# A change to a kernel

A Trainium2 kernel in raw Bass. Each change is traced through the code before it is run; then its result is given, and at the end why.

## The inputs

From the reference program:

~~~python
D_MODEL = 2048
BATCH = 1
SEQ = 256
DEPTH = 1
GRID_W = 64
CTX_LEN = 256
MIX_WIDTH = D_MODEL
DA_HEADS = 8
DA_QK_DIM = 64
DA_V_DIM = 2 * DA_QK_DIM
DA_WIDTH = DA_HEADS * DA_V_DIM
NA_HEADS = 8
NA_HEAD_DIM = 128
NA_WIDTH = NA_HEADS * NA_HEAD_DIM
NA_WIN_ROWS = 8
NA_WIN_COLS = 16
Q_BLOCK = 128
ROPE_BASE = 10000.0
NORM_EPS = 1e-6
SUBLN_EPS = 1e-5
IN_COLS = 4 * DA_WIDTH + 4 * NA_WIDTH
NA_OFF = 4 * DA_WIDTH
CHUNK = 64
D_MIX = D_MODEL
D_CONV = D_MIX // 2
D_MLSTM = D_MIX - D_CONV
CONV_K = 3
M_HEADS = 8
M_HEAD_DIM = D_MLSTM // M_HEADS
D_IN = 3 * D_CONV + 4 * D_MLSTM + 2 * M_HEADS
PEER_HEADS = 8
N_KEYS = 128
N_EXPERTS = N_KEYS * N_KEYS
PEER_TOPK = 16
PEER_QDIM = 256
PEER_HALF = PEER_QDIM // 2
PEER_BLOCK = 128
ALPHA = (2 * DEPTH) ** 0.25
BETA = (8 * DEPTH) ** -0.25
LN_EPS = 1e-5
_drawn_inputs = setup_inputs
def setup_inputs(seed=0):
    out = dict(first_inputs(seed))
    for name, value in second_inputs(seed + 1).items():
        if name != "x":
            out[name + "_2"] = value
    return out
def setup_inputs(seed=0):
    import zlib
    import numpy as np
    out = dict(_drawn_inputs(seed))
    spreads = {}
    factors = {'norm_g': 8.0,
     'b_mod': 3.572,
     'lam_q1': 8.0,
     'lam_k1': 8.0,
     'lam_q2': 3.851,
     'lam_k2': 8.0,
     'subln_g': 8.0,
     'rpb': 8.0,
     'ln_in_b_2': 4.67,
     'conv_b_2': 8.0,
     'mh_norm_g_2': 5.159,
     'ln1_b_2': 5.065,
     'ln2_b_2': 5.616}
    for name, (base, spread) in spreads.items():
        noise = np.random.default_rng([zlib.crc32(name.encode()), seed]).standard_normal(out[name].shape)
        drawn = base * np.exp(spread * noise) if base else spread * noise
        out[name] = __import__('jax').numpy.asarray(drawn.astype(out[name].dtype))
    for name, factor in factors.items():
        out[name] = (out[name] * factor).astype(out[name].dtype)
    return out
~~~

## The kernel

This version passes the check below. Parts that the changes do not touch are left out, as marked.

~~~python
import concourse.bass as bass
from concourse import mybir
from contextlib import ExitStack, contextmanager
T = 256
D = 2048
P = 128
KT = D // P
TT = T // P
WA = 1024
HEADS = 8
SLAB = 1024
LAMBDA_INIT = 0.2
# ... lines 13 to 17 left out
NRAW = 4
C_IDENT, C_ONES, C_TRI, C_IOTA = 0, 128, 256, 384
# ... lines 20 to 26 left out
def peer_block_kernel(nc, io):
# ... lines 28 to 51 left out
    with ctx:
        def keep(name, shape, dt=F):
            return ctx.enter_context(nc.sbuf_tensor(name, shape, dt))
        raw = keep("raw", [P, NRAW, SLAB])
# ... lines 56 to 66 left out
        def pairs(eng, before, body, items=2 * HEADS):
# ... lines 68 to 83 left out
        def load_slabs(sp, src, base, first, last):
            def one(reg, off):
# ... lines 86 to 89 left out
                sp.dma_start(raw[:, off % NRAW, :], src(src_at)).then_inc(raw_ready[off % NRAW], 16)
# ... lines 91 to 97 left out
        def round_slab(act, reg, m):
            raw_wait(act, (reg, m))
            for x, half in enumerate(HALVES):
                act.wait_ge(multiplied, halves(reg, m) + (x + 1))
                act.activation(w_hi[m % 2][:, half], raw[:, m % NRAW, half], ACT.Copy).then_inc(hi_ready, 1)
        def split_slab(dve, reg, m):
            for x, half in enumerate(HALVES):
                dve.wait_ge(hi_ready, halves(reg, m) + (x + 1))
                dve.tensor_tensor(w_lo[m % 2][:, half], raw[:, m % NRAW, half], w_hi[m % 2][:, half].bitcast(F),
# ... lines 107 to 133 left out
        PS = ctx.enter_context(nc.psum_tensor("PS", [P, 8, 512], F))
        cst = keep("cst", [P, C_KEEP])
        ident = cst[:, C_IDENT:C_IDENT + P]
# ... lines 137 to 177 left out
        def transpose_z(pe, src, b, z_tr, from_act, from_dve):
            if b >= 4:
                pe.wait_ge(from_dve if b % 2 else from_act, b // 2 - 1)
            for k in range(2):
                for t in range(TT):
                    last = pe.transpose(PS[:, BANKS[b % 4], (2 * k + t) * P:(2 * k + t + 1) * P],
                                        src[:, t, (2 * b + k) * P:(2 * b + k + 1) * P], ident)
# ... lines 185 to 220 left out
        def head_act(act, y, g, x_hi, m, z_tr, from_act, from_dve, head_hi, parted):
            def hi(b):
                act.wait_ge(from_dve if b % 2 else from_act, b // 2 + 1)
                act.activation(x_hi[:, 2 * b:2 * b + 2, :], y[:, b % 4, :, :], ACT.Copy).then_inc(head_hi, 1)
# ... lines 225 to 261 left out
                        c = slice(k * 512, (k + 1) * 512)
                        last = mm3(pe, outs[t], (x_hi[:, kk, tok], x_lo[:, kk, tok]), (w_hi[n % 2][:, c], w_lo[n % 2][:, c]),
                                   False, kk == KT - 1)
                        if t:
                            last.then_inc(multiplied, 1)
                if t == 0:
                    last.then_inc(first_tile, 1)
        def scale_of(dve, step, t):
            step(dve.reciprocal(mv[:, t, 4:5], mv[:, t, 3:4]))
            return dve.scalar_tensor_tensor(mv[:, t, 6:7], mv[:, t, 0:1], -1.0, mv[:, t, 4:5], ALU.mult, ALU.mult)
        def z_act(act, to, t, cols):
            act.activation(to[:, t, cols], h_buf[:, t, cols], ACT.Identity, bias=mv[:, t, 6:7], scale=mv[:, t, 4:5])
        def z_dve(dve, to, t, cols):
            dve.tensor_scalar(to[:, t, cols], h_buf[:, t, cols], mv[:, t, 4:5], mv[:, t, 6:7], ALU.mult, ALU.add)
        def finish_piece(dve, hz, n, par, par_in, made):
            x, t, c = n // 8, n // 4 % 2, n % 4
            if n == 0:
                dve.wait_ge(par_in[0], par_in[1])
            if n == 8:
                dve.wait_ge(made, 8)
            piece = hz[:, t, c * 512:(c + 1) * 512]
            dve.tensor_tensor(piece, piece, par[x][:, c * 512:(c + 1) * 512], (ALU.mult, ALU.add)[x]).then_inc(made, 1)
        h_buf = nc.alloc_sbuf_tensor_at("h_buf", [P, TT, D], F, offset=H_OFFSET)
        stats = keep("stats", [P, TT, 4, 6])
        mv = keep("mv", [P, TT, 8])
        lnc = keep("lnc", [P, 4, KT])
        with ExitStack() as first:
            def buf(name, shape, dt=F, where=first):
                return where.enter_context(nc.sbuf_tensor(name, shape, dt))
            csta = buf("csta", [P, C_ALL - C_KEEP])
            perm = csta[:, C_PERM - C_KEEP:C_PERM - C_KEEP + P]
            cos_t = csta[:, C_COS - C_KEEP:C_COS - C_KEEP + T]
            sin_t = csta[:, C_SIN - C_KEEP:C_SIN - C_KEEP + T]
            na_mask = csta[:, C_NAMASK - C_KEEP:C_NAMASK - C_KEEP + 64]
            gateT = buf("gateT", [P, KT])
            csilu = buf("csilu", [P, KT, 2])
            cc = nc.alloc_sbuf_tensor_at("cc", [P, KT, 2, P // 2], F, offset=H_OFFSET)
            bm = buf("bm", [P, 48 + KT])
            lam = buf("lam", [P, 8])
            o_a = buf("o_a", [P, TT, WA])
            o_b = buf("o_b", [P, TT, WA])
            ss = buf("ss", [P, 3, HEADS, TT])
            sub_g = buf("sub_g", [P, P])
            late = first.enter_context(ExitStack())
            x_at = nc.sbuf_base
            x_hi = buf("x_hi", [P, KT, 2 * T], R, late)
            x_lo = buf("x_lo", [P, KT, 2 * T], R, late)
            with ExitStack() as ph:
                xs = buf("xs", [P, 4, D], F, ph)
                xT = buf("xT", [P, KT, 2 * T], F, ph)
                junk = xT[:, 4:8, :].rearrange("p a b -> p (a b)")
                cin = buf("cin", [P, KT, 2], F, ph)
                cex = buf("cex", [P, KT, 2], F, ph)
                lamv = buf("lamv", [P, 4, 64], F, ph)
                lamp = buf("lamp", [P, 2, 64], F, ph)
                ms = buf("ms", [P, 4, 4], F, ph)
                mk = buf("mk", [P, KT, 2, 2], F, ph)
                ab = buf("ab", [P, KT, 2], F, ph)
                c_hi = buf("c_hi", [P, KT, 2], R, ph)
                c_lo = buf("c_lo", [P, KT, 2], R, ph)
                pick2 = buf("pick2", [P, 2], F, ph)
                srow = buf("srow", [P, 512], F, ph)
                c_rows = nc.alloc_sbuf_tensor_at("c_rows", [P, KT, 4, P // 4], R, offset=H_OFFSET + KT * P * 4)
                x_in = [sem(f"x_in{i}") for i in range(4)]
                c_in = sem("c_in")
                exp_c, silu_c, rows_c, sq, rms_asked, rms_given, normed, tr, tr_out, tr_outv, lam_asked, lam_given = (
                    sem(n) for n in ("exp_c", "silu_c", "rows_c", "sq", "rms_asked", "rms_given", "normed", "tr", "tr_out", "tr_outv",
                                     "lam_asked", "lam_given"))
                shift_hi, shift_lo, shift_mm, shift_row, shift_tr, shifted, scale_mm, scaled, affine, x_round = (
                    sem(n) for n in ("shift_hi", "shift_lo", "shift_mm", "shift_row", "shift_tr", "shifted", "scale_mm", "scaled",
                                     "affine", "x_round"))
                N_EACH = N_MOD // 2
                def shift_place(i):
                    return i if i < 8 else 8 + 2 * (i - 8) + 1
                def scale_place(i):
                    return 8 + 2 * i if i < N_EACH - 8 else N_EACH + i
                def place_free(sp, n):
                    for i in range(N_EACH):
                        if shift_place(i) == n:
                            sp.wait_ge(shift_lo, 2 * i + 2)
# ... lines 342 to 347 stand in the diff
                    @blk.sync
                    def _(sp):
                        sp.dma_start(cin[:, :, :], io["c_cols"]).then_inc(c_in, 16)
                        for n in range(N_MOD):
                            if n >= NRAW:
                                place_free(sp, n - NRAW)
                            sp.dma_start(raw[:, n % NRAW, :], src_mod(n)).then_inc(raw_ready[n % NRAW], 16)
                        for n in range(NRAW):
                            place_free(sp, N_MOD - NRAW + n)
                            sp.dma_start(raw[:, n, :], src_a(n)).then_inc(raw_ready[n], 16)
                    @blk.gpsimd
                    def _(pool):
                        clear_last_stage(pool)
                        small_load(pool, cst[:, :], io["consts"][:, 0:C_KEEP])
                        small_load(pool, csta[:, :], io["consts"][:, C_KEEP:C_ALL])
                        small_load(pool, bm[:, :], io["mod_cols"])
                        small_load(pool, lamv[:, :, :].rearrange("p a b -> p (a b)"), bcast(io["lam_in"]))
                        with loop(pool, KT - 2) as k:
                            pool.wait_ge(x_round, k + 1)
                            pool.tensor_tensor(x_lo[:, k, :], xT[:, k, :], x_hi[:, k, :].bitcast(F), ALU.subtract)
                    @blk.scalar
                    def _(act):
                        for t in range(4):
                            act.dma_start(xs[:, t, :], io["x" if t < 2 else "ctx"][(t % 2) * P:(t % 2 + 1) * P, :])\
                               .then_inc(x_in[t], 16)
                        act.wait_ge(c_in, 16)
                        act.activation(cex[:, :, :], cin[:, :, :], ACT.Exp, scale=-1.0).then_inc(exp_c, 1)
                        act.sem_inc(hi_ready, 2 * N_MOD)
                        def square(t):
                            act.wait_ge(x_in[t], 16)
                            if t:
                                act.wait_ge(sq, t)
                            act.activation(junk[:, :], xs[:, t, :], ACT.Square, accum_out=ms[:, t, 0:1]).then_inc(sq, 1)
                        def shift_round(i):
                            m = shift_place(i)
                            raw_wait(act, (None, m))
                            for x, half in enumerate(HALVES):
                                if i >= 2:
                                    act.wait_ge(shift_mm, 2 * (i - 2) + x + 1)
                                act.activation(w_hi[i % 2][:, half], raw[:, m % NRAW, half], ACT.Copy).then_inc(shift_hi, 1)
                        def rounded(k):
                            act.wait_ge(affine, k + 1)
                            act.activation(x_hi[:, k, :], xT[:, k, :], ACT.Copy).then_inc(x_round, 1)
                        square(0)
                        for i in range(8):
                            shift_round(i)
                            if i in (1, 3, 5):
                                square((i + 1) // 2)
                        for t in range(4):
                            act.wait_ge(rms_asked, t + 1)
                            act.activation(ms[:, t, 2:3], ms[:, t, 1:2], ACT.Sqrt).then_inc(rms_given, 1)
                        for p in range(N_EACH - 8):
                            shift_round(8 + p)
                            if p % 8 == 0:
                                act.wait_ge(shift_mm, 2 * (p + 8))
                                if p:
                                    act.wait_ge(shift_tr, p // 8)
                                act.activation(srow[:, :], PS[:, 6 + p // 8 % 2, :], ACT.Copy).then_inc(shift_row, 1)
                            for k in turns_at(p - 1):
                                if k % 2 == 0:
                                    act.wait_ge(tr, k + 1)
                                    act.activation(xT[:, k, :], PS[:, k % 4, :], ACT.Copy).then_inc(tr_out, 1)
                            if p % 2 == 1 and p >= 5:
                                rounded((p - 5) // 2)
                        act.wait_ge(shift_mm, 2 * N_EACH)
                        act.wait_ge(shift_tr, 3)
                        act.activation(srow[:, :], PS[:, 7, :], ACT.Copy).then_inc(shift_row, 1)
                        act.wait_ge(lam_asked, 1)
                        act.activation(lam[:, 2:4], lam[:, 0:2], ACT.Exp).then_inc(lam_given, 1)
                        for k in range((N_EACH - 8 - 5) // 2 + 1, KT):
                            if k == KT - 1:
                                act.wait_ge(shift_mm, 2 * N_EACH)
                                round_slab(act, None, base["a"])
                            rounded(k)
                    @blk.vector
                    def _(dve):
                        step = chain(dve, "dve0")
                        dve.wait_ge(exp_c, 1)
                        step(dve.tensor_scalar(cex[:, :, :], cex[:, :, :], 1.0, None, ALU.add))
                        step(dve.reciprocal(cex[:, :, :], cex[:, :, :]))
                        step(dve.tensor_tensor(csilu[:, :, :], cin[:, :, :], cex[:, :, :], ALU.mult))
                        step(dve.tensor_copy(c_hi[:, :, :], csilu[:, :, :]))
                        step(dve.tensor_tensor(c_lo[:, :, :], csilu[:, :, :], c_hi[:, :, :].bitcast(F), ALU.subtract))
                        for a, part in enumerate((c_hi, c_lo)):
                            i = dve.tensor_copy(c_rows[:, :, 2 * a:2 * a + 2, :],
                                                part[:, :, :].bitcast(F)[:, :, :, None].broadcast_to([P, KT, 2, P // 4]))
                        i.then_inc(rows_c, 1)
                        dve.tensor_copy(cc[:, :, :, :], csilu[:, :, :, None].broadcast_to([P, KT, 2, P // 2])).then_inc(silu_c, 1)
                        def shift_split(i):
                            m = shift_place(i)
                            for x, half in enumerate(HALVES):
                                dve.wait_ge(shift_hi, 2 * i + x + 1)
                                dve.tensor_tensor(w_lo[i % 2][:, half], raw[:, m % NRAW, half], w_hi[i % 2][:, half].bitcast(F),
                                                  ALU.subtract).then_inc(shift_lo, 1)
                        def ask(t):
                            dve.wait_ge(sq, t + 1)
                            dve.tensor_scalar(ms[:, t, 1:2], ms[:, t, 0:1], 1.0 / D, 1e-6, ALU.mult, ALU.add)\
                               .then_inc(rms_asked, 1)
                        biases = bm[:, 0:2 * KT].rearrange("p (a k) -> p k a", a=2)
                        def shifts(c):
                            dve.wait_ge(shift_tr, c + 1)
                            four = slice(4 * c, 4 * c + 4)
                            dve.tensor_tensor(mk[:, four, 0, :], PS[:, 6 + c % 2, 0:8].rearrange("p (k w) -> p k w", w=2),
# ... lines 451 to 457 stand in the diff
                            step(dve.scalar_tensor_tensor(ab[:, k, :], mk[:, k, 1, :], 1.0,
                                                          bm[:, 48 + k:49 + k].broadcast_to([P, 2]), ALU.add, ALU.mult))
                            dve.wait_ge(shifted, k // 4 + 1)
                            if k % 2 == 0:
                                dve.wait_ge(tr_out, k // 2 + 1)
                            else:
                                dve.wait_ge(tr_outv, k // 2 + 1)
                            for w in range(2):
                                part = xT[:, k, w * T:(w + 1) * T]
                                i = dve.tensor_scalar(part, part, ab[:, k, w:w + 1], mk[:, k, 0, w:w + 1], ALU.mult, ALU.add)
                            i.then_inc(affine, 1)
                        for i in range(8):
                            shift_split(i)
                            if i in (0, 2, 4, 6):
                                ask(i // 2)
                        for t in range(4):
                            dve.wait_ge(rms_given, t + 1)
                            step(dve.reciprocal(ms[:, t, 3:4], ms[:, t, 2:3]))
                            dve.tensor_scalar(xs[:, t, :], xs[:, t, :], ms[:, t, 3:4], None, ALU.mult).then_inc(normed, 1)
# ... lines 477 to 482 stand in the diff
                            for k in turns_at(p - 1):
# ... lines 484 to 491 stand in the diff
                            if k == KT - 4:
                                shifts(3)
                                dve.wait_ge(lam_given, 1)
                                step(dve.tensor_tensor(lam[:, 4:5], lam[:, 3:4], lam[:, 2:3], ALU.subtract))
                                dve.tensor_scalar(lam[:, 7:8], lam[:, 4:5], -LAMBDA_INIT, None, ALU.add)
                            modulate(k)
                            if k == KT - 2:
                                dve.sem_inc(lo_ready, 2 * N_MOD)
                                split_slab(dve, None, base["a"])
                        for k in range(KT - 2, KT):
                            dve.wait_ge(x_round, k + 1)
                            dve.tensor_tensor(x_lo[:, k, :], xT[:, k, :], x_hi[:, k, :].bitcast(F), ALU.subtract)
                    @blk.tensor
                    def _(pe):
                        pe.sem_inc(multiplied, 4 + 2 * N_MOD)
                        pe.wait_ge(rows_c, 1)
                        def shift(i):
                            for k in range(2):
                                pe.wait_ge(shift_lo, 2 * i + k + 1)
                                if i % 8 == 0 and k == 0 and i >= 16:
                                    pe.wait_ge(shifted, i // 8 - 1)
                                col = slice(k * 512, (k + 1) * 512)
                                kk = 2 * (i % 8) + k
                                rows = c_rows[:, kk, :, :].rearrange("p w c -> p (w c)")
                                pe.matmul(PS[:, 6 + i // 8 % 2, :], rows, w_hi[i % 2][:, col], start=(kk == 0), stop=False)
                                pe.matmul(PS[:, 6 + i // 8 % 2, :], rows, w_lo[i % 2][:, col], start=False, stop=(kk == KT - 1))\
                                    .then_inc(shift_mm, 1)
                        def turn_rows(c):
                            pe.wait_ge(shift_row, c + 1)
                            pe.wait_ge(small, 64)
                            for b in range(4):
                                last = pe.matmul(PS[:, 6 + c % 2, 2 * b:2 * b + 2], srow[:, b * P:(b + 1) * P], pick2[:, :],
                                                 start=True, stop=True)
# ... lines 525 to 536 stand in the diff
                        for i in range(8):
                            shift(i)
                        pe.wait_ge(silu_c, 1)
                        for p in range(N_EACH):
                            scale(p)
                            if p < N_EACH - 8:
                                shift(8 + p)
                            if p % 8 == 0:
                                turn_rows(p // 8)
                            for k in turns_at(p):
                                if k >= 4:
                                    pe.wait_ge(tr_out if k % 2 == 0 else tr_outv, k // 2 - 1)
                                for t in range(4):
                                    if k == 0:
                                        pe.wait_ge(normed, t + 1)
                                    last = pe.transpose(PS[:, k % 4, t * P:(t + 1) * P], xs[:, t, k * P:(k + 1) * P], ident)
                                last.then_inc(tr, 1)
            def weigh_a(dve, step, g, mean, root):
                part = (1.0 - LAMBDA_INIT) ** 2
                if g == 0:
                    dve.tensor_scalar(ss[:, 1, :, :], ss[:, 0, :, :], 1.0 / P / part, 1e-5 / part, ALU.mult, ALU.add)\
                       .then_inc(mean, 1)
                if 1 <= g < 5:
                    g3 = o_b[:, (g - 1) // 2, (g - 1) % 2 * 512:((g - 1) % 2 + 1) * 512].rearrange("p (h c) -> p h c", c=P)
                    step(dve.tensor_tensor(g3, g3, sub_g[:, None, :].broadcast_to([P, 4, P]), ALU.mult))
                if g == 5:
                    dve.wait_ge(root, 1)
                    step(dve.reciprocal(ss[:, 2, :, :], ss[:, 0, :, :]))
                if 6 <= g < 6 + HEADS:
                    for t in range(TT):
                        at = slice((g - 6) * P, (g - 5) * P)
                        dve.scalar_tensor_tensor(o_a[:, t, at], o_a[:, t, at], ss[:, 2, g - 6, t:t + 1], o_b[:, t, at],
                                                 ALU.mult, ALU.mult)
            def mask_bias(dve, n):
                if n == 0:
                    dve.wait_ge(bias_in, 64)
                b = bias[:, n // HEADS, n % HEADS, :].rearrange("p (r c) -> p r c", c=64)
                dve.tensor_tensor(b, b, na_mask[:, None, :].broadcast_to([P, 4, 64]), ALU.add)
            def project(half_name, q_sb, k_sb, v_sb, g_sb, rope, nxt, ph, more_loads):
                n = half_name
                m0 = base[n]
                src = src_a if n == "a" else src_b
                acc_free, copied, permuted, perm_free, mean, root = (
                    sem(f"{x}_{n}") for x in ("acc_free", "copied", "permuted", "perm_free", "mean", "root"))
                if rope:
                    staged = buf(f"staged_{n}", [P, 2, T], F, ph)
                    roped = buf(f"roped_{n}", [P, 2, 2, T], F, ph)
                else:
                    diag = o_b[:, 0, 0:512].rearrange("p (b c) -> p b c", b=4)
                    diag_made, gate_mm, gate_out = (sem(x) for x in ("diag_made", "gate_mm", "gate_out"))
                with stage() as blk:
                    @blk.sync
                    def _(sp):
                        load_slabs(sp, src, base[n], NRAW, N_WIN_A)
                        load_slabs(sp, nxt[0], nxt[1], 0, NRAW)
                    @blk.gpsimd
                    def _(pool):
                        clear_last_stage(pool)
                        more_loads(pool)
                    @blk.scalar
                    def _(act):
                        act.sem_inc(acc_free, 2)
                        for part, dst, width in ((0, q_sb, T), (1, k_sb, 2 * T)):
                            m1 = m0 + 16 * part
                            with loop(act, HEADS, 2) as j:
                                for u in range(2):
                                    round_slab(act, j * 2, m1 + 2 * u + 1)
                                    round_slab(act, j * 2, m1 + 2 * u + 2)
                                    wait_multiplied(act, j * 2, m1 + 2 * u + 2)
                                    if not rope:
                                        act.activation(dst[:, j + u, :], PS[:, u, 0:width], ACT.Copy).then_inc(acc_free, 1)
                                        continue
                                    act.wait_ge(perm_free, j + (8 * part + u + 1))
                                    if part:
                                        act.activation(dst[:, j + u, T:2 * T], PS[:, u, T:2 * T], ACT.Copy)
                                    act.activation(staged[:, u, :], PS[:, u, 0:T], ACT.Copy).then_inc(acc_free, 1)
                        for part, dst, nt in ((2, v_sb, 4), (3, g_sb, 2)):
                            for c in range(2):
                                m1 = m0 + 16 * part + 8 * c
                                for g in range(8):
                                    if n == "b" or m1 + g + 1 < m0 + N_WIN_A:
                                        round_slab(act, None, m1 + g + 1)
                                    if n == "b" and (part, c, g) == (2, 0, 2):
                                        act.wait_ge(mean, 1)
                                        act.activation(ss[:, 0, :, :], ss[:, 1, :, :], ACT.Sqrt).then_inc(root, 1)
                                    gq = (8 * c + g) // 2 - 1
                                    if n == "b" and part == 3 and g % 2 == 0 and 0 <= gq < 4:
                                        act.wait_ge(gate_mm, gq + 1)
                                        act.activation(gate_b[:, gq * 512:(gq + 1) * 512], PS[:, 6 + gq % 2, :], ACT.Copy)\
                                           .then_inc(gate_out, 1)
                                wait_multiplied(act, None, m1 + 8)
                                for t in range(nt):
                                    i = act.activation(dst[:, t, c * 512:(c + 1) * 512], PS[:, 4 * ((c + 1) % 2) + t, :],
                                                       ACT.Copy if part == 2 else ACT.Silu)
                                i.then_inc(copied, 1)
                    @blk.vector
                    def _(dve):
                        if rope:
                            dve.sem_inc(perm_free, 2)
# ... lines 636 to 649 left out
                        for g in range(32 if n == "b" else 31):
                            split_slab(dve, None, m0 + 32 + g + 1)
                            if n == "b":
# ... lines 653 to 655 left out
                                if 16 <= g < 24 and g % 2 == 0:
# ... lines 657 to 659 left out
                                    for b in range(4):
                                        i = dve.tensor_scalar(diag[:, b, :], ident, gateT[:, 4 * gq + b:4 * gq + b + 1], None, ALU.mult)
# ... lines 662 to 696 left out
            def attend_a(q_sb, k_sb, v_sb, g_sb, ph):
# ... lines 698 to 710 left out
                with stage() as blk:
# ... lines 712 to 730 left out
                    def _(pe):
# ... lines 732 to 752 left out
                        def gate_slab(reg, n, half):
# ... lines 754 to 757 left out
                            for j in range(8):
                                last = pe.matmul(PS[:, 5 + 2 * (n % 2), 0:P], raw[:, (2 * n + half) % NRAW, j * P:(j + 1) * P],
# ... lines 760 to 762 left out
                        def item(reg, e):
                            t = e % 2
                            pe.wait_ge(attn, past(reg, e + 1, 2))
                            for c in range(4):
                                last = pe.transpose(PS[:, 4, c * P:(c + 1) * P], at_[:, t, c * P:(c + 1) * P], ident)
# ... lines 768 to 821 left out
                    def _(act):
# ... lines 823 to 829 left out
                        def item(reg, e):
                            t = e % 2
                            act.wait_ge(attnT, past(reg, e + 1, 2))
                            act.activation(atT[:, t, :], PS[:, 4, :], ACT.Copy).then_inc(attnT_sb, 1)
# ... lines 834 to 839 left out
                            act.activation(o_a[:, t, feats], PS[:, 6, 0:P], ACT.Copy).then_inc(o_out, 1)
# ... lines 841 to 849 left out
            def attend_b(q_sb, k_sb, v_sb, g_sb, bias, ph):
# ... lines 851 to 858 left out
                with stage() as blk:
# ... lines 860 to 871 left out
                    def _(pe):
# ... lines 873 to 886 left out
                        def item(reg, e):
                            t = e % 2
                            pe.wait_ge(exps, past(reg, e + 1, 2))
                            for c in range(4):
                                last = pe.transpose(PS[:, 4 + t, c * P:(c + 1) * P], at_[:, t, c * P:(c + 1) * P], ident)
# ... lines 892 to 924 left out
                    def _(act):
# ... lines 926 to 931 left out
                        def item(reg, e):
                            t = e % 2
                            act.wait_ge(attnT, past(reg, e + 1, 2))
                            act.activation(atT[:, t, :], PS[:, 4 + t, :], ACT.Copy).then_inc(attnT_sb, 1)
# ... lines 936 to 939 left out
                            act.activation(o_b[:, t, feats], PS[:, 6 + t, 0:P], ACT.Copy,
# ... lines 941 to 983 left out
            with ExitStack() as ph:
# ... lines 985 to 991 left out
                tr, rnd, cp, ob_gated, xin, gated, resid, squared, asked, given, weighted, scaled, first_tile, padded = (
                    sem(x + "_1") for x in ("tr", "rnd", "cp", "ob_gated", "xin", "gated", "resid",
                                            "squared", "asked", "given", "weighted", "scaled", "first_tile", "padded"))
                m0 = base["out"]
                with stage() as blk:
# ... lines 997 to 1009 left out
                    def _(pe):
                        both = [o_a, o_b]
                        def turn(b):
# ... lines 1013 to 1015 left out
                            for k in range(2):
                                for t in range(TT):
                                    kk = 2 * b + k
                                    src = both[kk // 8][:, t, (kk % 8) * P:(kk % 8 + 1) * P]
                                    last = pe.transpose(PS[:, b % 4, (2 * k + t) * P:(2 * k + t + 1) * P], src, ident)
# ... lines 1021 to 1035 left out
                    def _(act):
                        def turned(b):
                            act.wait_ge(tr, b + 1)
                            act.activation(oc_hi[:, 2 * b:2 * b + 2, :], PS[:, b % 4, :].rearrange("p (k t) -> p k t", k=2),
                                           ACT.Copy).then_inc(rnd, 1)
# ... lines 1041 to 1061 left out
                        act.wait_ge(scaled, 1)
# ... lines 1063 to 1066 left out
                        act.wait_ge(scaled, 2)
                        z_act(act, h_buf, 1, slice(D // 2, D))
                    @blk.vector
                    def _(dve):
# ... lines 1071 to 1137 left out
                        scale_of(dve, step, 0).then_inc(scaled, 1)
# ... lines 1139 to 1142 left out
                        scale_of(dve, step, 1).then_inc(scaled, 1)
                        dve.wait_ge(scaled, 2)
# ... lines 1145 to 1190 left out
        (a_copied, c_copied, zed, conved, mixed_hi, mixed, scores, tri, exps, wts, nums, num_sb, hms, asked_c, given_c, recip_c,
         scaled, tr_c, rnd_c, cp_c) = (
            sem(x + "_3") for x in ("a_copied", "c_copied", "zed", "conved", "mixed_hi", "mixed", "scores", "tri", "exps", "wts",
                                    "nums", "num_sb", "hms", "asked_c", "given_c", "recip_c", "scaled", "tr_c", "rnd_c", "cp_c"))
# ... lines 1195 to 1202 left out
        with stage() as blk:
# ... lines 1204 to 1232 left out
            def _(pe):
# ... lines 1234 to 1256 left out
                for c in range(4):
                    if c >= 2:
                        pe.wait_ge(vo_free, c - 1)
                    for g in range(8):
                        token_slab(pe, [PS[:, 2 * (c % 2) + t, :] for t in range(TT)], None, m0 + 32 + 8 * c + g, g, h_hi, h_lo)
                        if (c, g) == (0, 4):
                            pe.wait_ge(g_dve, 1)
                            pe.wait_ge(acc_free, 2 * HEADS + 2)
                            for a in range(2):
                                for t in range(TT):
                                    last = pe.transpose(PS[0:HEADS, 7, a * T + t * P:a * T + (t + 1) * P], lg[:, t, 4 * a, :], ident)
# ... lines 1268 to 1309 left out
                for i, (c, g) in enumerate(OUT2):
# ... lines 1311 to 1325 left out
                    if i in (8, 10):
                        pe.wait_ge(scaled, 2 * HEADS)
                        pe.wait_ge(c_copied, HEADS)
                        pe.wait_ge(zed, HEADS)
                        for b in range(i - 8, i - 6):
                            if b >= 2:
                                pe.wait_ge(cp_c, b - 1)
                            for k in range(2):
                                for t in range(TT):
                                    last = pe.transpose(PS[:, 6 + b % 2, (2 * k + t) * P:(2 * k + t + 1) * P],
                                                        hm[:, t, 2 * b + k, :], ident)
                            last.then_inc(tr_c, 1)
            @blk.scalar
            def _(act):
                head_act(act, y_in, 0, h_hi, m0, z_tr, from_act, from_dve, head_hi, parted)
                act.sem_inc(acc_free, 2)
                def query_key(reg, dst, n, part, u, rounds=(0, 1)):
# ... lines 1343 to 1346 left out
                    act.activation(dst[:, past(reg, n), :], PS[:, 6 + u, 0:T], ACT.Copy).then_inc(acc_free, 1)
# ... lines 1348 to 1350 left out
                act.activation(wg_hi[:, :, :], wg[:, :, :], ACT.Copy).then_inc(wg_round, 1)
# ... lines 1352 to 1358 left out
                for c in range(4):
                    for g in range(8):
# ... lines 1361 to 1367 left out
                        if i == 6:
                            act.wait_ge(g_tr, 1)
                            act.activation(row[:, 0:2, :], PS[0:HEADS, 7, :].rearrange("p (a t) -> p a t", a=2), ACT.Copy)\
# ... lines 1371 to 1374 left out
                        if i == 14:
                            act.wait_ge(g_trb, 1)
                            act.activation(colb[:, :, :, :].rearrange("p t a h -> p (t a h)"), PS[:, 7, 0:32], ACT.Copy)\
# ... lines 1378 to 1381 left out
                    for t in range(TT):
                        if c < 2:
                            i = act.activation(v2[:, t, 4 * c:4 * c + 4, 0:P],
                                               PS[:, 2 * (c % 2) + t, :].rearrange("p (h e) -> p h e", h=4), ACT.Copy)
# ... lines 1386 to 1389 left out
                def a_copy(e):
# ... lines 1391 to 1393 left out
                    act.activation(a_sb[:, e % 2, :], PS[:, 5, 0:T], ACT.Copy).then_inc(a_copied, 1)
                def c_copy(e):
# ... lines 1396 to 1398 left out
                    act.activation(c_sb[:, e % 2, :], PS[:, 6, 0:T], ACT.Copy).then_inc(c_copied, 1)
# ... lines 1400 to 1406 left out
                def num_copy(e):
# ... lines 1408 to 1410 left out
                    act.activation(num[:, e % 2, :, :], PS[:, 4, 0:2 * (P + 1)].rearrange("p (t e) -> p t e", t=2),
                                   ACT.Copy).then_inc(num_sb, 1)
                def mix_round(e):
                    act.wait_ge(conved, e + 1)
                    act.activation(mix_hi[:, e, :], yc[:, e % 2, 1, :], ACT.Copy).then_inc(mixed_hi, 1)
# ... lines 1416 to 1429 left out
                for i in range(N_OUT2):
# ... lines 1431 to 1438 left out
                    if i == 6:
                        act.wait_ge(recip_c, 1)
                        for h in range(HEADS):
                            n = HEADS + h
                            act.activation(hm[:, 1, h, :], hm[:, 1, h, :], ACT.Copy, scale=hv[:, n, 4:5]).then_inc(scaled, 1)
                    if 8 <= i < 12:
                        b = i - 8
                        act.wait_ge(tr_c, b + 1)
                        act.activation(mix_hi[:, 8 + 2 * b:10 + 2 * b, :], PS[:, 6 + b % 2, :].rearrange("p (k t) -> p k t", k=2),
                                       ACT.Copy).then_inc(rnd_c, 1)
# ... lines 1449 to 1458 left out
            def _(dve):
# ... lines 1460 to 1592 left out
                for i in range(N_OUT2):
# ... lines 1594 to 1605 left out
                    if i == 5:
# ... lines 1607 to 1609 left out
                        for h in range(HEADS):
                            dve.tensor_scalar(hm[:, 0, h, :], hm[:, 0, h, :], hv[:, h, 4:5], None, ALU.mult).then_inc(scaled, 1)
# ... lines 1612 to 1663 left out
        with ExitStack() as ph:
# ... lines 1665 to 1701 left out
            def round_half(act, m, x, done):
                raw_wait(act, (None, m))
                act.wait_ge(multiplied, done)
                act.activation(w_hi[m % 2][:, HALVES[x]], raw[:, m % NRAW, HALVES[x]], ACT.Copy).then_inc(hi_ready, 1)
            def split_half(dve, m, x, rounded):
                dve.wait_ge(hi_ready, rounded)
                dve.tensor_tensor(w_lo[m % 2][:, HALVES[x]], raw[:, m % NRAW, HALVES[x]], w_hi[m % 2][:, HALVES[x]].bitcast(F),
# ... lines 1709 to 1712 left out
            with stage() as blk:
# ... lines 1714 to 1855 left out
                def split_weights(act, dve, j, u):
                    n = past(j, u)
                    if act is not None:
                        act.wait_ge(weighed, n // 2 * 2 + 2 if j is None else j + 2)
                        wait_multiplied(act, None if j is None else j * 2, v0 - 4 + 2 * u + 2)
                        act.activation(wj_hi[u % 2][:, :], wt[:, n, :], ACT.Copy).then_inc(wj_round, 1)
# ... lines 1862 to 1866 left out
                def _(act):
# ... lines 1868 to 1871 left out
                    act.activation(qp[:, 0, :], PS[:, 6, 0:T], ACT.Copy).then_inc(q_free, 1)
                    def query(reg, n):
# ... lines 1874 to 1877 left out
                        act.activation(qp[:, n % 2, :], PS[:, 2 + n % 2, 0:T], ACT.Copy).then_inc(q_free, 1)
# ... lines 1879 to 1904 left out
                    def wide(reg, j):
# ... lines 1906 to 1910 left out
                        act.activation(part[:, j % 2, :], PS[:, 6 + j % 2, T:2 * T], ACT.Copy).then_inc(low_out, 1)
# ... lines 1912 to 1943 left out
                def _(dve):
# ... lines 1945 to 2044 left out
                    step(dve.tensor_tensor(eq[:, 0, 0, 0:P], ident, cst[:, C_IOTA:C_IOTA + P], ALU.mult))
# ... lines 2046 to 2156 left out
    half = lambda o: np.concatenate([feature_slabs(w_in[:, o:o + 2 * WA]), token_slabs(w_in[:, o + 2 * WA:o + 4 * WA])])
# ... lines 2158 to 2200 left out
~~~

## The check

Each version is built for the chip and then run in the instruction-level simulator with its race detector on. The run must end, and the outputs must be finite and agree with the reference within bounds. A version can fail by a data race, a semaphore race, a deadlock, NaN or inf, wrong values, a read of memory that it has not written, or a refusal by the build. The simulator fills memory that was never written with NaN and refuses most reads of bytes that still belong to an earlier tile.

## Change 1, to the kernel above

~~~diff
--- before.py
+++ after.py
@@ -342,6 +342,8 @@
                         if scale_place(i) == n:
                             sp.wait_ge(scale_mm, i + 1)
                 FIRST_TURN = 2
+                def scale_at(k):
+                    return PS[:, 4 + k % 2, k // 2 % 4 * P:(k // 2 % 4 + 1) * P]
                 def turns_at(p):
                     return range(2 * (p - FIRST_TURN), 2 * (p - FIRST_TURN) + 2) if 0 <= p - FIRST_TURN < KT // 2 else ()
                 with stage() as blk:
@@ -451,7 +453,7 @@
                                               biases[:, four, 0][:, :, None].broadcast_to([P, 4, 2]), ALU.add).then_inc(shifted, 1)
                         def modulate(k):
                             dve.wait_ge(scale_mm, 2 * k + 2)
-                            i = dve.tensor_tensor(mk[:, k, 1, :], PS[:, 4 + k % 2, 0:P].rearrange("p (w c) -> p w c", w=2)[:, :, 0],
+                            i = dve.tensor_tensor(mk[:, k, 1, :], scale_at(k).rearrange("p (w c) -> p w c", w=2)[:, :, 0],
                                                   biases[:, k, 1:2].broadcast_to([P, 2]), ALU.add)
                             i.then_inc(scaled, 1)
                             dve.wait_ge(scaled, k + 1)
@@ -477,6 +479,8 @@
                         dve.wait_ge(small, 64)
                         step(dve.tensor_tensor(pick2[:, :], ident[:, 0:64:32], ident[:, 64:P:32], ALU.add))
                         for p in range(N_EACH - 8):
+                            if p % 2 == 0 and p >= 4:
+                                modulate((p - 4) // 2)
                             shift_split(8 + p)
                             if p % 8 == 1:
                                 shifts(p // 8)
@@ -484,8 +488,6 @@
                                 if k % 2 == 1:
                                     dve.wait_ge(tr, k + 1)
                                     dve.tensor_copy(xT[:, k, :], PS[:, k % 4, :]).then_inc(tr_outv, 1)
-                            if p % 2 == 0 and p >= 4:
-                                modulate((p - 4) // 2)
                         step(dve.tensor_tensor(lamp[:, :, :], lamv[:, 0:4:2, :], lamv[:, 1:4:2, :], ALU.mult))
                         dve.tensor_reduce(lam[:, 0:2], lamp[:, :, :], X, ALU.add).then_inc(lam_asked, 1)
                         for k in range((N_EACH - 8 - 4) // 2, KT):
@@ -525,12 +527,12 @@
                             last.then_inc(shift_tr, 1)
                         def scale(i):
                             k, half = i // 2, i % 2
-                            if half == 0 and k >= 2:
-                                pe.wait_ge(scaled, k - 1)
+                            if half == 0 and k >= 8:
+                                pe.wait_ge(scaled, k - 7)
                             m = scale_place(i)
                             raw_wait(pe, (None, m))
                             for j in range(8):
-                                last = pe.matmul(PS[:, 4 + k % 2, 0:P], raw[:, m % NRAW, j * P:(j + 1) * P],
+                                last = pe.matmul(scale_at(k), raw[:, m % NRAW, j * P:(j + 1) * P],
                                                  cc[:, 8 * half + j, :, :].rearrange("p w c -> p (w c)"),
                                                  start=(half == 0 and j == 0), stop=(half == 1 and j == 7))
                             last.then_inc(scale_mm, 1)
~~~

### Trace

1. The hunks.
- Hunk 1 adds `scale_at(k)`: PSUM bank `4 + k % 2`, columns `k // 2 % 4 * P` onward, 128 wide.
- Hunk 2 makes the VectorE read in `modulate(k)` use `scale_at(k)` in place of columns 0:128; `mk`, `scale_mm` and `scaled` are touched as before.
- Hunks 3 and 4 move `modulate((p - 4) // 2)` from the end of VectorE trip p to its start, ahead of `shift_split(8 + p)`; this involves `tr_out`, `tr_outv`, `shifted` and `shift_lo`.
- Hunk 5 makes TensorE write `scale_at(k)` and loosens its wait from `scaled >= k - 1` (k >= 2) to `scaled >= k - 7` (k >= 8).

2. Constants. `kk = 2 * (i % 8) + k` and the final `wait_ge(shift_tr, 3)` give four shift groups of 8 slabs, so N_EACH = 32. The VectorE loop runs p = 0..23 with `modulate` k = 0..9 at p = 4..22. The tail starts at (32 - 8 - 4) // 2 = 10, which agrees. `turns_at(p)` is 2(p-2), 2(p-2)+1 for p = 2..9.

3. Operands. k = 0: bank 4, 0:128. k = 1: bank 5, 0:128. k = 2: bank 4, 128:256. k = 6: bank 4, 384:512. k = 8: bank 4, 0:128. k = 15: bank 5, 384:512. All lie inside 512 fp32 columns. Writer and reader use the same function, and `dve.wait_ge(scale_mm, 2 * k + 2)` puts the read after both halves of group k.

4. Written-bits. Does `start=True` of group k+2 damage group k? It clears the bank's bits, not its data. Group k is complete by then, since matmuls start and complete in program order. Group k+1 lies in the other bank, and shifts use banks 6 and 7. The values survive.

5. Byte reuse. Group 8 overwrites the columns of group 0 after `scaled >= 1`, which is the increment on the read of group 0. Group 15 waits for 8, the read of group 7. By address the reuse is ordered.

6. The moved `modulate`: can it deadlock? At p = 4, `modulate(0)` needs:
- `scale_mm >= 2`, from TensorE trip 1;
- `shifted >= 1`, from `shifts(0)` at VectorE p = 1;
- `tr_out >= 1`, from ScalarE trip 3, after `tr >= 1` from TensorE trip 2.

TensorE trip 2 needs `shift_split(10)`, done at VectorE p = 2. At p = 6, `modulate(1)` needs `tr_outv >= 1`, made at VectorE p = 3. At p = 12, `modulate(4)` needs `shifted >= 2`, made at p = 9. At p = 20, `modulate(8)` needs `shifted >= 3`, made at p = 17, and `scale_mm >= 18`, from TensorE trip 17, which needs `shift_split(24)` at p = 16 and `scaled >= 1`. At p = 22, `modulate(9)` needs trip 19, hence `shift_split(26)` at p = 18. Every need is met by an earlier trip, so there is no cycle. `rounded((p - 5) // 2)` only receives `affine` earlier.

7. Bank sharing. Is the read of group k ordered against the writes of group k+2, which go to the same bank on all 128 partitions? The Trainium skill, "PSUM — Partial Sum Buffer", states that two engines on one bank and quadrant collide even at disjoint columns, and that guards must go by bank, not by address. The removed wait `scaled >= k - 1` was that guard: group 2 waited for the read of group 0.

8. k = 0 against group 2 (`scale(4)`, `scale(5)`). `scale(4)` opens TensorE trip 4 and waits only on `raw_wait`. Trip 3 needs `shift_lo >= 24` from `shift_split(11)` at VectorE p = 3, and its transposes k = 2, 3 have no `tr_out` wait. `modulate(0)` comes after `shift_split(11)` in the VectorE queue, so that increment says nothing about the read. The slab of `scale(4)` is `scale_place(4)` = 16. Its DMA follows `place_free(12)`, which is `scale_mm >= 3`, and earlier shift places, at most slot 11, `shift_lo >= 20`. None of these follows the read. The body of `raw_wait` is left out; it serves three engines and the loads increment `raw_ready`.

So `scale(4)`, writing bank 4 columns 128:256, is unordered against the read of bank 4 columns 0:128. Both become ready shortly after `shift_split(11)`. `scale(5)` is ordered, because `shift(12)` precedes it and waits on `shift_split(12)`, which now follows `modulate(0)`.

9. Middle and last trips. At p = 12, the read of group 4 (bank 4, 256:384) meets `scale(12)`, group 6 (bank 4, 384:512), in the same way. In the tail no shift holds TensorE. Beside `raw_wait`, `scale(24)` and `scale(25)`, group 12 in bank 4, have only the wait for `scaled >= 5`, while `modulate(10)` reads bank 4. Group 15 waits for 8 while group 13 is read from bank 5. Both halves are unordered there.

10. Weighing. Bounds, accumulation, byte reuse and progress all close on printed lines. The missing order between the VectorE read and the TensorE write on one bank is certain in the semaphore graph. It is met first at `modulate(0)` against `scale(4)` in bank 4, and it recurs up to group 15. The remaining doubt is whether the detector compares PSUM by bank or by bytes, as the columns are disjoint; the Trainium skill does not say. The forecast is a data race in the form of a PSUM bank conflict.

Verdict before the run: it fails with a data race (chance of passing: 14 in 100).

### Result

The version failed with a data race.

~~~text
PsumBankConflict: PSUM bank conflict (core 0): PE WRITE(PS) and the earlier DVE READ(PS) both use PSUM bank 4, partitions 0-31, and nothing orders them: the earlier instruction is DVE instruction #48 and engine PE is only synchronized with DVE instructions through #46.
Prior Instruction I-562 : DVE TensorTensor wait:S[scale_mm]>=2 out=[dt.float32@mk_set+2:[[64, 128], [1, 2]]] in=[dt.float32@PS_set+2048:[[4096, 128], [64, 2]], dt.float32@bm_set+16:[[64, 128], [0, 2]]] op=AluOpType.add  update:S[scaled]++1
Current Instruction I-961 :  PE Matmult wait:S[raw_ready0]>=80 out=[dt.float32@PS_set+2176:[[4096, 128], [1, 128]]] in=[dt.float32@cc_50_set:[[2048, 128], [1, 128]], dt.float32@raw_set:[[4096, 128], [1, 128]]] start_tensor_calc=True stop_tensor_calc=False tile_size=(128, 128) tile_position=(0, 0) 
~~~

## Why change 1 failed

Another version passed the same check. Against the failing version (the hunks that bear on the fault; 2 others are left out):

~~~diff
--- before.py
+++ after.py
@@ -343,7 +343,7 @@
                             sp.wait_ge(scale_mm, i + 1)
                 FIRST_TURN = 2
                 def scale_at(k):
-                    return PS[:, 4 + k % 2, k // 2 % 4 * P:(k // 2 % 4 + 1) * P]
+                    return PS[:, 2 + k % 4, 0:P]
                 def turns_at(p):
                     return range(2 * (p - FIRST_TURN), 2 * (p - FIRST_TURN) + 2) if 0 <= p - FIRST_TURN < KT // 2 else ()
                 with stage() as blk:
@@ -527,8 +527,8 @@
                             last.then_inc(shift_tr, 1)
                         def scale(i):
                             k, half = i // 2, i % 2
-                            if half == 0 and k >= 8:
-                                pe.wait_ge(scaled, k - 7)
+                            if half == 0 and k >= 4:
+                                pe.wait_ge(scaled, k - 3)
                             m = scale_place(i)
                             raw_wait(pe, (None, m))
                             for j in range(8):
@@ -546,12 +546,12 @@
                             if p % 8 == 0:
                                 turn_rows(p // 8)
                             for k in turns_at(p):
-                                if k >= 4:
-                                    pe.wait_ge(tr_out if k % 2 == 0 else tr_outv, k // 2 - 1)
+                                if k >= 2:
+                                    pe.wait_ge(tr_out if k % 2 == 0 else tr_outv, k // 2)
                                 for t in range(4):
                                     if k == 0:
                                         pe.wait_ge(normed, t + 1)
-                                    last = pe.transpose(PS[:, k % 4, t * P:(t + 1) * P], xs[:, t, k * P:(k + 1) * P], ident)
+                                    last = pe.transpose(PS[:, k % 2, t * P:(t + 1) * P], xs[:, t, k * P:(k + 1) * P], ident)
                                 last.then_inc(tr, 1)
             def weigh_a(dve, step, g, mean, root):
                 part = (1.0 - LAMBDA_INIT) ** 2
~~~

The change puts groups k and k+2 in different columns of one bank and drops `pe.wait_ge(scaled, k - 1)`, which in the passing kernel held group 2 until group 0 had been read. The new wait starts at `k >= 8` and guards only byte reuse.

I-562 is the read in `modulate(0)`: `scale_mm>=2`, offset 2048 = 4 × 512, bank 4. I-961 is the first matmul of `scale(4)`: offset 2176 = 2048 + 128, and `raw_ready0>=80` is the fifth load into slot 0, place 16. TensorE is synchronized with VectorE only through #46, likely the last half of `shift_split(11)`, while the read is #48.

The rule comes from the Trainium skill, "PSUM — Partial Sum Buffer": two engines on one bank and quadrant collide even at disjoint columns. The message applies the same rule. A chip would be harmed whenever the two overlap in time: `PSUM_COLLISION`, status 1004, and mostly wrong reads (not run).

The repair is a cure. `PS[:, 2 + k % 4, 0:P]` gives four consecutive groups separate banks, and `pe.wait_ge(scaled, k - 3)` holds group k until group k-4, the previous user of its bank, is read. Banks 2 and 3 are freed by moving the transposes to `PS[:, k % 2, ...]`, with the wait tightened to `k // 2` from `k >= 2`.

The trace in hindsight. Steps 7 and 8 decided it: they named the removed wait as the bank guard and found `modulate(0)` against `scale(4)` in bank 4, the pair reported. Step 8 rested on the left-out body of `raw_wait`; the message shows I-961 waiting only on `raw_ready0>=80`. Its aside that `raw_wait` serves three engines is not shown, as the printed calls come from ScalarE and TensorE only; nothing rests on it. Steps 2 and 6 rested on N_EACH = 32, inferred and not printed. The doubt in step 10 is settled: the detector compares by bank and quadrant, since the columns were disjoint. The later conflicts of step 9 were not run; the passing version does not have them, as groups k and k+2 lie in different banks there.

To carry over. When a change packs several matmul results into columns of one PSUM bank and loosens the wait, check that every TensorE write is ordered against reads of the same bank and quadrant by other engines, not only against reads of the same columns.
